# A change to a kernel

A Trainium2 kernel in raw Bass. Each change is traced through the code before it is run; then its result is given, and at the end why.

## The inputs

From the reference program:

~~~python
D_MODEL = 1024
BATCH = 1
SEQ = 256
DEPTH = 1
N_MEM = 256
SC_WIDTH = D_MODEL
SC_KERNEL = 3
CF_WIDTH = D_MODEL
CF_KERNEL = 31
XA_HEADS = 4
XA_HEAD_DIM = D_MODEL // XA_HEADS
PEER_HEADS = 8
PEER_NKEYS = 128
PEER_TOPK = 16
PEER_QDIM = 256
PEER_HALF = PEER_QDIM // 2
PEER_EXPERTS = PEER_NKEYS * PEER_NKEYS
PEER_CHUNK = 128
IN_COLS = 3 * SC_WIDTH + 2 * CF_WIDTH + 2 * D_MODEL
EPS = 1e-6
N_HEADS_A = 8
N_KV_A = 2
HEAD_DIM_A = 64
WINDOW = 128
BLOCK = 128
N_HEADS_B = 8
QK_NOPE = 64
QK_ROPE = 32
V_DIM_B = 64
Q_LORA = 256
KV_LORA = 128
ROPE_THETA = 10000.0
D_FF = 4 * D_MODEL
WIDTH_A = N_HEADS_A * HEAD_DIM_A
WIDTH_B = N_HEADS_B * V_DIM_B
KV_WIDTH_A = N_KV_A * HEAD_DIM_A
Q_HEAD_B = QK_NOPE + QK_ROPE
KV_HEAD_B = QK_NOPE + V_DIM_B
SPLITS = (D_MODEL, D_MODEL, WIDTH_A, KV_WIDTH_A, KV_WIDTH_A, Q_LORA, KV_LORA, QK_ROPE)
D_IN = int(sum(SPLITS))
SPLIT_IDX = tuple(int(i) for i in np.cumsum(SPLITS)[:-1])
_drawn_inputs = setup_inputs
def setup_inputs(seed=0):
    out = dict(first_inputs(seed))
    for name, value in second_inputs(seed + 1).items():
        if name != "x":
            out[name + "_2"] = value
    return out
def setup_inputs(seed=0):
    import zlib
    import numpy as np
    out = dict(_drawn_inputs(seed))
    spreads = {}
    factors = {'cf_b_pw1': 2.769,
     'cf_ln_g': 2.745,
     'cf_ln_b': 2.704,
     'norm_xa_g': 5.932,
     'norm_mem_g': 4.809,
     'q_a_norm_2': 7.439,
     'kv_a_norm_2': 4.657,
     'post_norm_mix_2': 3.743,
     'pre_norm_mlp_2': 12.825,
     'post_norm_mlp_2': 16.539,
     'sinks_2': 5.993}
    for name, (base, spread) in spreads.items():
        noise = np.random.default_rng([zlib.crc32(name.encode()), seed]).standard_normal(out[name].shape)
        drawn = base * np.exp(spread * noise) if base else spread * noise
        out[name] = __import__('jax').numpy.asarray(drawn.astype(out[name].dtype))
    for name, factor in factors.items():
        out[name] = (out[name] * factor).astype(out[name].dtype)
    return out
~~~

## The kernel

This version passes the check below. Parts that the changes do not touch are left out, as marked.

~~~python
from contextlib import ExitStack
import concourse.bass as bass
from concourse import mybir
F32, F32R, BF16 = mybir.dt.float32, mybir.dt.float32r, mybir.dt.bfloat16
I32, U32 = mybir.dt.int32, mybir.dt.uint32
ALU = mybir.AluOpType
ACT = mybir.ActivationFunctionType
AX = mybir.AxisListType.X
P = 128
SEQ = 256
D = 1024
DT = D // P
NC = SEQ // P
# ... lines 14 to 16 left out
PH, NKEYS, TOPK = 8, 128, 16
HA, HDA, KVA = 8, 64, 2
HB, NOPE, ROPE = 8, 64, 32
QHB, KVHB = NOPE + ROPE, 128
FF = 4096
RING, SLOT = 3, 2048
LEAD = 2
PAIRS = PH // 2
SEEN = 3 * P
ROWS_EARLY, ROWS_LATE = 5, 11
GROUP = 4
DIAGS = 8
LAST_GROUPS = ((0, 4), (4, 8), (8, 12), (12, 14), (14, 15), (15, 16))
FH = FF // P // 2
# ... lines 31 to 54 left out
def gate_tile(t):
    return ("ga", "gb")[t // DT], t % DT
def plan():
    p, split = [], {}
    def add(weight, blocks, name, per, engine, first=0):
        for n, b in enumerate(blocks):
            p.append((weight, b, [(name, first + n * per + j) for j in range(per)], engine))
    def other(name, n, engine, first=0):
        p.append((None, 0, [(name, first + i) for i in range(n)], engine))
    for b in range(4):
        add("w_in", [16 + b], "g", 2, "act", 2 * b)
        add("w_in", [12 + b], "a", 2, "dve", 2 * b)
    for b in range(4):
        add("w_in", [4 + b], "c", 2, "act", 2 * b)
        add("w_in", [8 + b], "x", 2, "dve", 2 * b)
        add("w_in", [b], "b", 2, "dve", 2 * b)
    add("w_in", range(20, 24), "gsc", 2, "act")
    add("w_in", range(24, 28), "gcf", 2, "act")
# ... lines 73 to 80 left out
    for pair in range(PAIRS):
        add("w_peer_q", [2 * pair, 2 * pair + 1], "pq", 2, "act", 4 * pair)
# ... lines 83 to 85 left out
    p.append(("w_in_2_tail", 0, [("ckv", 0), ("kr", 0)], "act"))
    add("w_in_2", [11], "cq", 2, "act")
    other("kv_square", 1, "act")
    p.append(("w_in_2", 10, [("ka", 0), ("va", 0), ("va", 1)], "act"))
# ... lines 90 to 93 left out
    for i in range(HA + HB + 3):
# ... lines 95 to 98 left out
        elif i == 1:
            p.append(("w_kv_b_2", 0, [("kn", h) for h in range(HB)], "act"))
        elif i == 2:
            other("vb", 4, "act")
        elif i == 3:
            other("krot", 1, "dve")
            p.append(("w_q_b_2", 0, [("qb", h) for h in range(HB // 2)], "act"))
        elif i == 4:
            other("qb", HB // 2, "act", HB // 2)
        elif i in ROTATED:
            other("qrot", 2, "dve", ROTATED[i])
        for t in GATE_TILES.get(i, ()):
            if t % 2 == 0:
                split[gate_tile(t + 1)] = "w_in_2", t // 2
                p.append(("w_in_2", t // 2, [gate_tile(t)], "act"))
            else:
                p.append((None, 0, [gate_tile(t)], "act"))
# ... lines 116 to 118 left out
    for half in range(2):
        add("w_up_2", range(8 * half, 8 * half + 8), "up", 2, "dve", FH * half)
        add("w_down_2", range(half, 16, 2), "down", 1, ("act", "dve")[half], 8 * half)
    return p, split
PLAN, SECOND_OF = plan()
LOADS = [(weight, b) for weight, b, _, _ in PLAN if weight]
LOAD_AT = {key: i for i, key in enumerate(LOADS)}
TILES = [(name, i, engine) for _, _, tiles, engine in PLAN for name, i in tiles]
TILE_AT = {(name, i): t for t, (name, i, _) in enumerate(TILES)}
LOAD_OF = {tile: LOAD_AT[weight, b] for weight, b, tiles, _ in PLAN if weight for tile in tiles}
LOAD_OF.update((tile, LOAD_AT[key]) for tile, key in SECOND_OF.items())
LAST_TILE = [max(TILE_AT[tile] for tile in LOAD_OF if LOAD_OF[tile] == i) for i in range(len(LOADS))]
FREE_ORDER = []
_seen = {"act": 0, "dve": 0}
for _, _, _e in TILES:
    _seen[_e] += 1
    FREE_ORDER.append((_e, _seen[_e]))
BEFORE_GATHERS = LOAD_OF["pq", 15]
DVE_BUSY = ([("w_in", b) for b in (*range(12), *range(20, 28))]
# ... lines 138 to 147 stand in the diff
    WHOLE_USE[_i] = 1 + sum(WHOLE_SLOT[_j] == _at for _j in WHOLE[:_n])
    OCCUPANT[_at] = _i
def slots_of(i):
    first = (i - (BEFORE_GATHERS - RING + 1)) % RING
    return i % RING, RING + 2 * first, RING + 2 * first + 1
LO_BY, HI_COUNT, RAW_COUNT = [], [], []
_seen = {"dve": 0, "pool": 0}
for _i in range(len(LOADS)):
    HI_COUNT.append(_i + 1 - sum(_j <= _i for _j in WHOLE))
    RAW_COUNT.append(sum(_j % RING == _i % RING and _j not in WHOLE for _j in range(_i + 1)))
    if _i in WHOLE:
        LO_BY.append(None)
        continue
    _e = "pool" if _i % 3 == 2 and _i not in BY_DVE or LOADS[_i] in DVE_BUSY else "dve"
    _seen[_e] += 1
    LO_BY.append((_e, _seen[_e]))
NORMS = [("mix", 8), ("mem", 8), ("ln_mean", 8), ("ln_var", 8), ("xa", 8), ("peer", 8), ("post_mix", 8), ("mlp", 8), ("post_mlp", 8)]
SQUARES = [(name, k) for name, k in NORMS if name != "ln_mean"]
ROOTS = [name for name, _ in NORMS if name != "ln_mean"]
NORM_AT = {name: i for i, (name, _) in enumerate(NORMS)}
NORMED = {}
_n = 0
for _name, _k in NORMS:
    if _name not in ("ln_mean", "xa", "mlp"):
        _n += _k
        NORMED[_name] = _n
SPLITS = {"h1": (8, 0, 0, None), "mem": (8, 1, 0, None), "sc": (8, 0, 0, ("gcf", 7)), "pw": (8, 1, 0, ("k", 7)),
          "merge": (8, 0, 0, ("sc", 7)), "xa": (8, 1, 0, ("pw", 7)), "o": (8, 0, 0, ("mix", 7)),
          "peer": (8, 1, 0, ("q", 7)), "oa": (4, 1, 0, ("qb", 7)), "ob": (4, 1, 4, ("qb", 7)),
          "wo": (8, 0, 0, ("gb", 7)), "mlp": (8, 1, 0, ("ob", 7)), "hid0": (FH, 2, 0, None),
          "hid1": (FH, 2, 0, ("down", 7))}
# ... lines 179 to 183 left out
SCALED = ("xa", "mlp")
# ... lines 185 to 191 left out
def two_blocks(nc, T):
    ctx = ExitStack()
    with ctx:
        def sem(name):
            return ctx.enter_context(nc.semaphore(name))
        def sb(name, words, dt=F32):
            return ctx.enter_context(nc.sbuf_tensor(name, [P, words], dt))
# ... lines 199 to 212 left out
        eps = sb("eps", 1)
# ... lines 214 to 229 left out
        sink_e = sb("sink_e", 2 * NC)
        row_all = sb("row_all", 2 * NC)
        row_inv = sb("row_inv", 2 * NC)
        def shared(*tensors):
            with ExitStack() as scope:
                return [scope.enter_context(nc.sbuf_tensor(name, [P, words], dt)) for name, words, dt in tensors]
        K2 = 2 * TOPK
        (rows_late,) = shared(("rows_late", ROWS_LATE * 2 * D, F32))
        raw = sb("raw", RING * SLOT)
        w_hi = sb("w_hi", RING * SLOT, F32R)
        w_lo = sb("w_lo", RING * SLOT, F32R)
        x_hi_b, x_lo_b = sb("x_hi_b", W, F32R), sb("x_lo_b", W, F32R)
        (rows_early, scores, q_peer, cand, top_v, top_i, top_f, fin_v, fin_i, part_i, part_f, pick, expert, gates,
         gsum, stage, pre, gel, weight) = shared(
            ("rows_early", ROWS_EARLY * 2 * D, F32), ("scores", NC * PAIRS * 4 * NKEYS, F32), ("q_peer", 8 * SEQ, F32),
            ("cand", 4 * NKEYS, F32), ("top_v", 2 * K2, F32), ("top_i", 2 * K2, U32), ("top_f", 2 * K2, F32),
# ... lines 246 to 251 stand in the diff
            ("sig", W, F32),
            ("cf_in", DT * CFW, F32),
            ("cx_in", DT * CXW, F32),
            ("c_buf", W, F32),
            ("cf_acc", W, F32), ("gate_sc", W, F32), ("gate_cf", W, F32))
        k_mem, v_mem, q_x, o_x, mem_raw = cf_in[:, 0:W], cx_in[:, 0:NC * D], c_buf, sig, cf_acc
        h_tok = squares
        square_gains, diag = h_norm[:, 0:D], h_norm[:, D:D + DIAGS * P]
# ... lines 260 to 266 left out
        def h_piece(c, k):
            return squares[:, c * D + k * P:c * D + (k + 1) * P]
# ... lines 269 to 272 left out
        late_places = list(range(RING))
        for load in range(BEFORE_GATHERS - RING + 1, BEFORE_GATHERS + 1):
            late_places += [RING + load % RING, 2 * RING + load % RING]
        late_places += [3 * RING, 3 * RING + 1]
        def expert_rows(k):
            if k < ROWS_EARLY:
                return rows_early[:, k * 2 * D:(k + 1) * 2 * D]
            at = late_places[k - ROWS_EARLY]
            return rows_late[:, at * 2 * D:(at + 1) * 2 * D]
        (gate_a, gate_b, q_a, k_a, v_a, c_q, c_kv, k_r, q_b, k_b, v_b, o_a, alibi) = shared(
            ("gate_a", W, F32), ("gate_b", W, F32), ("q_a", 4 * SEQ, F32), ("k_a", KVA * SEQ, F32),
            ("v_a", NC * P, F32), ("c_q", 2 * SEQ, F32), ("c_kv", SEQ, F32), ("k_r", SEQ, F32),
            ("q_b", HB * SEQ, F32), ("k_b", HB * SEQ, F32), ("v_b", NC * D, F32), ("o_a", 4 * SEQ, F32),
# ... lines 286 to 289 left out
        SEEN_BY = (slice(0, P), slice(P, SEEN))
        o_b = q_a
        (hid_hi, hid_lo, hid) = shared(("hid_hi", FH * SEQ, F32R), ("hid_lo", FH * SEQ, F32R), ("hid", 4 * SEQ, F32))
        x_hi.append(hid_hi)
        x_lo.append(hid_lo)
        psum = [ctx.enter_context(nc.psum_tensor(f"bank{i}", [P, 512], F32)) for i in range(8)]
        ACC = psum[0:4]
        STAT, SCORE, TRANS = psum[4], psum[5:7], (psum[7], psum[4])
        Y_ACC = [psum[5:7], (psum[4], psum[7])]
        H_STAT, X_STAT = psum[5], psum[6]
# ... lines 300 to 304 left out
        def k_of(name, lo=0, hi=None):
            at = CONST_AT[name]
            n = dict(CONSTS)[name]
            return const[:, at + lo:at + (n if hi is None else hi)]
# ... lines 309 to 313 left out
        raw_landed = [sem(f"raw_landed{i}") for i in range(RING)]
        whole_landed = [sem(f"whole_landed{i}") for i in range(SLOTS)]
# ... lines 316 to 328 left out
        acc_ready = sem("acc_ready")
# ... lines 330 to 362 left out
        rows_free = sem("rows_free")
# ... lines 364 to 386 left out
        def wait_tile(eng, name, i):
            eng.wait_ge(acc_ready, TILE_AT[name, i] + 1)
        def ring(buf, i):
            words = T[LOADS[i][0]].shape[2]
            return buf[:, (i % RING) * SLOT:(i % RING) * SLOT + words]
        def wait_halves_free(eng, i):
            if i >= RING and i - RING not in WHOLE:
                eng.wait_ge(acc_ready, LAST_TILE[i - RING] + 1)
            elif i - RING in WHOLE:
                eng.wait_ge(acc_ready, max(LAST_TILE[OCCUPANT[at]] for at in slots_of(i)[1:]) + 1)
        def w_lo_split(eng, api, i):
            eng.wait_ge(w_hi_ready, HI_COUNT[i])
            wait_halves_free(eng, i)
# ... lines 400 to 407 stand in the diff
            sp.dma_start(x_res[:].rearrange("p (t s) -> p t s", t=DT),
                         T["x_t"].rearrange("(t p) s -> p t s", p=P)).then_inc(x_landed, 16)
            def load(i):
                name, b = LOADS[i]
                if i >= RING and i - RING not in WHOLE:
                    engine, n = LO_BY[i - RING]
                    sp.wait_ge(w_lo_ready[engine], n)
                elif i - RING in WHOLE:
                    sp.wait_ge(acc_ready, LAST_TILE[OCCUPANT[i % RING]] + 1)
                sp.dma_start(ring(raw, i), T[name][b]).then_inc(raw_landed[i % RING], 16)
# ... lines 418 to 427 stand in the diff
            load(1)
            sp.dma_start(const[:], T["consts"]).then_inc(const_landed, 16)
            sp.dma_start(mem_raw.rearrange("p (t s) -> p t s", t=DT),
                         T["mem_t"].rearrange("(t p) s -> p t s", p=P)).then_inc(mem_landed, 16)
            sp.dma_start(pos_i, T["positions_2"].to_broadcast([P, SEQ])).then_inc(pos_landed, 16)
            sp.dma_start(pos_ci[:], T["positions_col"]).then_inc(pos_landed, 16)
            sp.dma_start(subkeys[:].rearrange("p (a n) -> p a n", a=2), T["subkeys_t"].rearrange("a c n -> c a n")).then_inc(subkeys_landed, 16)
            for i in range(2, BEFORE_GATHERS + 1):
                load(i)
            for i in WHOLE:
                load_whole(i)
            for i in range(WHOLE.stop, len(LOADS)):
                load(i)
            for half in range(2):
                tiles = slice(half * DT // 2, (half + 1) * DT // 2)
                sp.wait_ge(residual_added, DT + tiles.stop)
                sp.dma_start(T["out_t"].rearrange("(t p) s -> p t s", p=P)[:, tiles],
                             x_res[:].rearrange("p (t s) -> p t s", t=DT)[:, tiles]).then_inc(out_stored, 16)
            sp.wait_ge(out_stored, 32)
        @block.gpsimd
        def _(pool):
            g = nc.gpsimd
            g.memset(mean_d[:], 1.0 / D).then_inc(filled, 1)
# ... lines 451 to 456 left out
            g.memset(eps[:], EPS).then_inc(filled, 1)
            n_lo = [0]
            def subtract_to(last):
                while n_lo[0] <= min(last, len(LOADS) - 1):
                    if n_lo[0] not in WHOLE and LO_BY[n_lo[0]][0] == "pool":
# ... lines 462 to 464 left out
            def gathers(head, stage_at, first=False):
# ... lines 466 to 468 left out
                for k in range(TOPK):
                    if first:
                        if k == ROWS_EARLY:
                            for load in range(BEFORE_GATHERS - RING + 1, BEFORE_GATHERS + 1):
                                engine, n = LO_BY[load]
                                pool.wait_ge(w_lo_ready[engine], n)
                        elif k >= ROWS_EARLY + RING and (k - ROWS_EARLY - RING) % 2 == 0:
                            step = min((k - ROWS_EARLY - RING) // 2, RING - 1)
                            pool.wait_ge(acc_ready, LAST_TILE[BEFORE_GATHERS - RING + 1 + step] + 1)
                    else:
                        pool.wait_ge(rows_free, head * TOPK + (k + 1 - TOPK + DIAGS))
                        pool.sem_inc(slot_seen, 1)
                    g.indirect_dma_start(out=expert_rows(k), out_offset=None, in_=T["peer_uv"],
# ... lines 482 to 498 left out
            subtract_to(len(LOADS))
        @block.tensor
        def _(pe):
            tile = [0]
            def open_tile(name, i):
                t = tile[0]
                assert TILE_AT[name, i] == t, (name, i, t)
                if t >= 4:
                    engine, n = FREE_ORDER[t - 4]
                    pe.wait_ge(acc_freed[engine], n)
                tile[0] += 1
                return ACC[t % 4]
            def slot(name, b):
                i = LOAD_AT[name, b]
                engine, n = LO_BY[i]
                pe.wait_ge(w_lo_ready[engine], n)
                return ring(w_hi, i), ring(w_lo, i)
            def whole_slot(name, b):
                i = LOAD_AT[name, b]
                pe.wait_ge(whole_landed[WHOLE_SLOT[i]], 16 * WHOLE_USE[i])
                return whole(i)
            def linear_whole(name, which, wname, b, cols, lo=0, rows=P):
                w = whole_slot(wname, b)
                for j, i in enumerate(which):
                    out = open_tile(name, i)
                    for k in range(DT):
                        at = k * cols + lo + j * P
                        pe.wait_ge(h_ready, DT + k + 1)
                        mm = nc.tensor.matmul(by_chunk(out[0:rows, 0:SEQ]), w[:, at:at + rows], h_tile(k),
                                              start=(k == 0), stop=(k == DT - 1))
                    mm.then_inc(acc_ready, 1)
            def halves(x, k, cols=slice(0, SEQ)):
                _, pair, first, _ = SPLITS[x]
                pe.wait_ge(x_lo_ready, split_count(x, k))
                return ct(x_hi[pair], first + k)[:, cols], ct(x_lo[pair], first + k)[:, cols]
            def three(out, stationary, moving, first, last):
                (s_hi, s_lo), (m_hi, m_lo) = stationary, moving
                nc.tensor.matmul(out, s_hi, m_hi, start=first, stop=False)
                nc.tensor.matmul(out, s_hi, m_lo, start=False, stop=False)
                return nc.tensor.matmul(out, s_lo, m_hi, start=False, stop=last)
            def linear(name, which, wname, b, x, kt, cols, lo=0, rows=P, first_k=0, after=None):
                w = slot(wname, b)
                for j, i in enumerate(which):
                    out = open_tile(name, i)
                    for k in range(kt):
                        at = k * cols + lo + j * P
                        mm = three(out[0:rows, 0:SEQ], [half[:, at:at + rows] for half in w],
                                   halves(x, first_k + k), k == 0, k == kt - 1)
# ... lines 547 to 554 stand in the diff
                kt = NORMS[n][1]
                for k in range(kt) if only is None else only:
                    if k == 0 and n >= 1 and NORMS[n - 1][0] == "ln_mean":
                        pe.wait_ge(centred, DT)
                    elif k == 0 and n >= 1:
                        pe.wait_ge(rooted, ROOTS.index(NORMS[n - 1][0]) + 1)
                    ready(k)
                    mm = nc.tensor.matmul(STAT[:, 0:SEQ], ones[:], ct(src, k), start=(k == 0), stop=(k == kt - 1))
                    if k == kt - 1:
                        mm.then_inc(stat_ready, 1)
            def stat_sq(name, ones=mean_d, only=None):
                stat(name, lambda k: pe.wait_ge(squared, square_count(name, k)), squares, ones, only)
            def stat_after(name):
                def after(i):
                    if i >= 2:
                        stat_sq(name, only=[i - 2])
                    if i == DT - 1:
                        stat_sq(name, only=[i - 1, i])
                return after
            def attend_memory():
                for i in range(XH + 3):
                    if i < XH:
                        if i >= 2:
                            pe.wait_ge(s_exp, NC * (i - 1))
                        for c in range(NC):
                            for k in range(2):
                                mm = nc.tensor.matmul(ct(SCORE[i % 2], c), ct(q_x, 2 * i + k)[:, c * P:(c + 1) * P],
                                                      ct(k_mem, 2 * i + k), start=(k == 0), stop=(k == 1))
                        mm.then_inc(s_ready, 1)
                    if 2 <= i < XH + 2:
# ... lines 585 to 588 left out
                        for m in range(2):
                            for c in range(NC):
                                mm = nc.tensor.transpose(ct(TRANS[u % 2], m * NC + c, P),
                                                         ct(probs, u % 2, U2)[:, c * SEQ + m * P:c * SEQ + (m + 1) * P], ident)
                        mm.then_inc(pt_ready, 1)
                    if i >= 3:
                        u = i - 3
                        pe.wait_ge(pt_copied, u + 1)
                        out = open_tile("xpv", u)
                        for d in range(2):
                            for m in range(2):
                                at = m * D + u * XHD + d * P
                                mm = nc.tensor.matmul(ct(out, d), v_mem[:, at:at + P], ct(ct(probs_t, u % 2, U2), m),
                                                      start=(m == 0), stop=(m == 1))
                        mm.then_inc(acc_ready, 1)
            def scores(u):
# ... lines 605 to 614 left out
                for c in range(NC):
                    mm = nc.tensor.matmul(SCORE[u % 2][:, SEEN_BY[c]], q[:, c * P:(c + 1) * P], k[:, 0:(c + 1) * P],
                                          start=True, stop=True)
                mm.then_inc(s_ready, 1)
            def transpose_probs(u):
                pe.wait_ge(p_ready, u + 1)
                pe.wait_ge(pt_copied, u - 1)
                for n in range(3):
                    mm = nc.tensor.transpose(ct(TRANS[u % 2], n, P), ct(seen(probs, u), n, P), ident)
                mm.then_inc(pt_ready, 1)
            def sum_values(u):
# ... lines 626 to 628 left out
                out = open_tile(PV_TILES[kind], h)
                if kind == "a":
                    r = slice(HDA * (h % 2), HDA * (h % 2) + HDA)
                    values, row, at, width = v_a, P, (h // 4) * HDA, HDA
                else:
                    r = slice(NOPE * (h % 2), NOPE * (h % 2) + NOPE)
                    values, row, at, width = v_b, D, h * KVHB + NOPE, NOPE
                nc.tensor.matmul(out[r, 0:SEQ], values[:, at:at + width], pt[:, 0:SEQ], start=True, stop=False)
                nc.tensor.matmul(out[r, P:SEQ], values[:, row + at:row + at + width], pt[:, SEQ:SEEN],
                                 start=False, stop=True).then_inc(acc_ready, 1)
# ... lines 639 to 645 stand in the diff
            for b in range(4):
                for name, first in (("c", 4), ("x", 8), ("b", 0)):
                    linear(name, range(2 * b, 2 * b + 2), "w_in", first + b, "h1", DT, 256)
            for name, first in (("gsc", 20), ("gcf", 24)):
                for b in range(4):
                    linear(name, range(2 * b, 2 * b + 2), "w_in", first + b, "h1", DT, 256)
            for b in range(4):
                w = slot("w_kv", 4 + b)
                for c in range(NC):
                    out = open_tile("v", NC * b + c)
                    for k in range(DT):
                        mm = three(out[:, 0:256], halves("mem", k, slice(c * P, (c + 1) * P)),
                                   [half[:, k * 256:(k + 1) * 256] for half in w], k == 0, k == DT - 1)
                    mm.then_inc(acc_ready, 1)
            layer("k", "w_kv", "mem")
            stat("ln_mean", lambda k: pe.wait_ge(cf_ready, k + 1), cf_acc)
            for b in range(4):
                linear("sc", range(2 * b, 2 * b + 2), "sc_w_out", b, "sc", DT, 256)
                if b == 1:
                    stat_sq("ln_var")
            layer("pw", "cf_w_pw2", "pw")
            layer("mix", "w_mix_out", "merge", after=stat_after("xa"))
            layer("q", "w_q", "xa")
            wait_drained(pe, "q", 7)
            pe.wait_ge(const_landed, 16)
            attend_memory()
# ... lines 672 to 678 stand in the diff
                for c in range(NC):
                    out = open_tile("score", NC * pair + c)
                    for j in range(4):
                        mm = nc.tensor.matmul(out[:, j * P:(j + 1) * P], ct(q_peer, (4 * pair + j) % 8)[:, c * P:(c + 1) * P],
                                              subkeys[:, (j % 2) * NKEYS:(j % 2 + 1) * NKEYS], start=True, stop=True)
                    mm.then_inc(acc_ready, 1)
                for n in range(4 if pair == 0 else 0):
                    c, half = divmod(n, 2)
                    out = open_tile("htok", n)
                    for j in range(4):
                        mm = nc.tensor.transpose(out[:, j * P:(j + 1) * P],
                                                 ct(h_norm, 4 * half + j)[:, c * P:(c + 1) * P], ident)
                    mm.then_inc(acc_ready, 1)
            def bracket(c, start):
                for half in range(2):
                    mm = nc.tensor.matmul(Y_ACC[c][half][:, :], zeros[:], const[:, 0:512],
                                          start=start, stop=not start)
                return mm
            def add_rows(c, j, last=False):
                for k in range(TOPK):
                    pe.wait_ge(diag_ready, j * TOPK + (k + 1))
                    for t in range(DT):
                        mm = nc.tensor.matmul(ct(Y_ACC[c][t // 4], t % 4, P),
                                              expert_rows(k)[:, D + t * P:D + (t + 1) * P], ct(diag, k % DIAGS, P),
                                              start=False, stop=last and k == TOPK - 1 and t % 4 == 3)
                        if last and k == TOPK - 1 and t == DT // 2 - 1:
                            mm.then_inc(y_ready, 1)
                    mm.then_inc(y_ready if last and k == TOPK - 1 else rows_free, 1)
            def x_stats(c):
                pe.wait_ge(gains_spread, DT)
                for k in range(DT):
                    pe.wait_ge(x_squared, 2 * c + 1 + k // 4)
                    mm = nc.tensor.matmul(H_STAT[:, 0:P], ct(square_gains, k, P), h_piece(c, k),
                                          start=(k == 0), stop=(k == DT - 1))
                mm.then_inc(x_stat, 1)
                for k in range(DT):
                    mm = nc.tensor.matmul(X_STAT[:, 0:P], mean_d[:], h_piece(c, k), start=(k == 0), stop=(k == DT - 1))
                mm.then_inc(x_stat, 1)
            pe.sem_inc(rows_free, DIAGS)
            bracket(0, True)
            with pe.Fori(0, PH) as j:
# ... lines 720 to 722 left out
            add_rows(1, PH)
            add_rows(1, PH + 1)
            x_stats(0)
            with pe.Fori(PH + 2, 2 * PH - 1) as j:
                add_rows(1, j)
            add_rows(1, 2 * PH - 1, last=True)
# ... lines 729 to 731 left out
            def lora_stat(name, kt, ones, first):
                out = open_tile(name, 0)
                for k in range(kt):
                    pe.wait_ge(lora_squared, first + k + 1)
                    mm = nc.tensor.matmul(out[:, 0:SEQ], ones[:], ct(lora_squares, first + k),
                                          start=(k == 0), stop=(k == kt - 1))
                mm.then_inc(acc_ready, 1)
            def latent_keys():
                w = whole_slot("w_kv_b_2", 0)
                pe.wait_ge(lora_normed, 1)
                for h in range(HB):
                    out = open_tile("kn", h)
                    nc.tensor.matmul(out[0:NOPE, 0:SEQ], w[:, h * KVHB:h * KVHB + NOPE], c_kv[:],
                                     start=True, stop=True).then_inc(acc_ready, 1)
            def latent_values():
                w = whole_slot("w_kv_b_2", 0)
                for c in range(NC):
                    for part in range(2):
                        out = open_tile("vb", 2 * c + part)
                        nc.tensor.matmul(out[:, :], c_kv[:, c * P:(c + 1) * P], w[:, part * 512:(part + 1) * 512],
                                         start=True, stop=True).then_inc(acc_ready, 1)
            def latent_queries(heads):
                w = whole_slot("w_q_b_2", 0)
                for h in heads:
                    out = open_tile("qb", h)
                    for k in range(2):
                        pe.wait_ge(lora_normed, 2 + k)
                        at = k * HB * QHB + h * QHB
                        mm = nc.tensor.matmul(out[0:QHB, 0:SEQ], w[:, at:at + QHB], ct(c_q, k),
                                              start=(k == 0), stop=(k == 1))
                    mm.then_inc(acc_ready, 1)
            def beside_attention(i):
                if i == 0:
                    linear_whole("qa", range(2, 4), "w_in_2", 9, 256)
                elif i == 1:
                    latent_keys()
                elif i == 2:
                    latent_values()
                elif i == 3:
                    wait_drained(pe, "kr", 0)
                    out = open_tile("krot", 0)
                    nc.tensor.matmul(out[0:QHB, 0:SEQ], rot, k_r[NOPE:QHB, :], start=True, stop=True).then_inc(acc_ready, 1)
                    latent_queries(range(HB // 2))
                elif i == 4:
                    latent_queries(range(HB // 2, HB))
                elif i in ROTATED:
                    for h in (ROTATED[i], ROTATED[i] + 1):
                        out = open_tile("qrot", h)
                        wait_drained(pe, "qb", h)
                        nc.tensor.matmul(out[0:QHB, 0:SEQ], rot, ct(q_b, h)[NOPE:QHB, :],
                                         start=True, stop=True).then_inc(acc_ready, 1)
                for t in GATE_TILES.get(i, ()):
                    name, n = gate_tile(t)
                    linear_whole(name, [n], "w_in_2", t // 2, 256, lo=(t % 2) * P)
            linear_whole("ckv", range(1), "w_in_2_tail", 0, P + ROPE)
            linear_whole("kr", range(1), "w_in_2_tail", 0, P + ROPE, lo=P, rows=ROPE)
# ... lines 788 to 791 left out
            for c in range(NC):
                out = open_tile("va", c)
                for k in range(DT):
                    mm = nc.tensor.matmul(out[:, 0:P], h_piece(c, k), w[:, k * 256 + P:(k + 1) * 256],
                                          start=(k == 0), stop=(k == DT - 1))
                mm.then_inc(acc_ready, 1)
            lora_stat("q_square", 2, mean_q, 1)
            linear_whole("qa", range(2), "w_in_2", 8, 256)
            for i in range(HA + HB + 3):
                u = XH + i
                if i < HA + HB:
                    if i == 0:
                        wait_drained(pe, "qa", 0)
                    elif i == 2:
                        wait_drained(pe, "qa", 1)
                    elif i == 4:
                        wait_drained(pe, "qa", 3)
                    elif i >= HA:
# ... lines 810 to 812 left out
                    scores(u)
                if 2 <= i < HA + HB + 2:
                    transpose_probs(u - 2)
                if i >= 3:
                    sum_values(u - 3)
                beside_attention(i)
            for name, wname in (("oa", "w_o_a_2"), ("ob", "w_o_b_2")):
                for b in range(2):
                    linear(name, range(4 * b, 4 * b + 4), wname, b, name, 4, 512)
# ... lines 822 to 830 stand in the diff
            assert tile[0] == len(TILES)
        @block.scalar
        def _(act):
            s = nc.scalar
            def square(name, ready, src):
                for k in range(dict(NORMS)[name]):
                    square_tile(name, k, ready, src)
            def square_tile(name, k, ready, src):
# ... lines 839 to 842 left out
            def split_hi(x, k, ready, src, **scale):
                _, pair, first, reader = SPLITS[x]
                if reader is not None and k == 0:
                    act.wait_ge(acc_ready, TILE_AT[reader] + 1)
# ... lines 847 to 852 left out
            def ahead(name, i):
                if (name, i) in LOAD_OF:
                    at = LOAD_OF[name, i]
                    if at not in WHOLE:
                        round_to(min(at + LEAD, BEFORE_GATHERS) if at <= BEFORE_GATHERS else at + LEAD)
            def round_to(last):
                while n_hi[0] <= min(last, len(LOADS) - 1):
                    i = n_hi[0]
                    n_hi[0] += 1
                    if i in WHOLE:
                        continue
                    act.wait_ge(raw_landed[i % RING], 16 * RAW_COUNT[i])
                    wait_halves_free(act, i)
                    s.activation(ring(w_hi, i), ring(raw, i), ACT.Copy).then_inc(w_hi_ready, 1)
            def normed_tile(norm_name):
                first = NORMED[norm_name] - dict(NORMS)[norm_name]
# ... lines 869 to 871 left out
            def root(name):
                act.wait_ge(stat_ready, NORM_AT[name] + 1)
                n = ROOTS.index(name)
                if n:
                    if ROOTS[n - 1] in SCALED:
                        wait_drained(act, {"xa": "q", "mlp": "up"}[ROOTS[n - 1]], 0)
                    else:
                        act.wait_ge(normed, NORMED[ROOTS[n - 1]])
                s.activation(root_buf[:], STAT[:, 0:SEQ], ACT.Sqrt, bias=eps[:, 0:1]).then_inc(rooted, 1)
            def drain(name, i, out, func=ACT.Copy, width=SEQ, bias=None, rows=slice(0, P)):
                ahead(name, i)
                wait_tile(act, name, i)
                more = {} if bias is None else {"bias": bias}
# ... lines 885 to 901 left out
            def exponents(u):
                kind, h = UNITS[u]
                act.wait_ge(s_front, u + 1)
                for c in range(NC):
# ... lines 906 to 909 left out
                    if kind == "a":
                        s.activation(sink_e[:, at:at + 1], v("sinks_2", h), ACT.Exp,
# ... lines 912 to 930 left out
            split_all("h1", normed_tile("mix"), h_norm)
            round_to(1)
            for b in range(4):
# ... lines 934 to 939 left out
                elif b == 1:
                    root("mem")
                elif b == 2:
# ... lines 943 to 955 left out
            for b in range(4):
                for c in range(NC):
                    i = NC * b + c
                    drain("v", i, v_mem[:, c * D + b * 256:c * D + (b + 1) * 256], width=256)
# ... lines 960 to 964 left out
            for b in range(2):
                ahead("sc", 2 * b)
            root("ln_var")
            for i in range(8):
                normed_tile("ln_var")(i)
                s.activation(ct(cf_acc, i), ct(sig, i), ACT.Sigmoid, bias=v("cf_ln_b", i)).then_inc(ln_sig, 1)
                if i % 2:
                    split_hi("pw", i - 1, lambda k: act.wait_ge(ln_out, k + 1), ct(sig, i - 1))
# ... lines 973 to 978 stand in the diff
                split_hi("merge", i, lambda k: act.wait_ge(merged, k + 1), ct(gate_sc, i))
            for i in range(8):
                ahead("mix", i)
                square_tile("xa", i, drained_tile("mix"), x_res)
                split_hi("xa", i, lambda k: None, ct(x_res, i), scale=v("norm_xa_g", i))
            root("xa")
            for i in range(8):
# ... lines 986 to 991 stand in the diff
            root("peer")
            split_all("peer", normed_tile("peer"), h_norm)
            def exp_gates(p):
                act.wait_ge(gates_in, p + 1)
                at = gates[:, bass.ds(p * K2, K2)]
                s.activation(at, at, ACT.Exp).then_inc(gates_exp, 1)
            for pair in range(PAIRS):
                for i in range(4 * pair, 4 * pair + 4):
                    drain("pq", i, ct(q_peer, i % 8))
# ... lines 1001 to 1006 left out
            def head(g_, side, groups=None):
                for q, (lo, hi) in enumerate(groups or [(at, at + GROUP) for at in range(0, TOPK, GROUP)]):
                    act.wait_ge(dotted, g_ * TOPK + hi)
                    s.activation(gel[:, lo:hi], pre[:, side * TOPK + lo:side * TOPK + hi], ACT.Gelu).then_inc(gelu_done, 1)
                    act.wait_ge(weight_ready, g_ * (TOPK // GROUP) + (q + 1))
                    for k in range(lo, hi):
                        act.wait_ge(rows_free, g_ * TOPK + (k + 1))
                        s.activation(ct(diag, k % DIAGS, P), ident, ACT.Copy,
                                     scale=weight[:, side * TOPK + k:side * TOPK + k + 1]).then_inc(diag_ready, 1)
            def square_x(c):
                for half in range(2):
                    act.wait_ge(y_added, 2 * c + half + 1)
                    s.activation(squares[:, c * D + half * 512:c * D + (half + 1) * 512].rearrange("p (t s) -> p t s", t=4),
                                 x_half(c, half), ACT.Square).then_inc(x_squared, 1)
            def root_of_h(c):
# ... lines 1022 to 1024 left out
                s.activation(pos_row[:, 0:P], H_STAT[:, 0:P], ACT.Sqrt, bias=eps_squared[:, 0:1]).then_inc(x_rooted, 1)
            def root_of_x(c):
                act.wait_ge(x_stat, 2 * c + 2)
                s.activation(pos_row[:, P:2 * P], X_STAT[:, 0:P], ACT.Sqrt, bias=eps[:, 0:1]).then_inc(x_rooted, 1)
# ... lines 1029 to 1032 left out
            head(PH, 0)
            exp_gates(PAIRS + 1)
            square_x(0)
            head(PH + 1, 1)
# ... lines 1037 to 1042 left out
            head(NC * PH - 2, 0)
            head(NC * PH - 1, 1, LAST_GROUPS)
            s.activation(sink_e[:, 0:1], eps[:, 0:1], ACT.Sqrt)
# ... lines 1046 to 1051 left out
            def root_of_lora(name):
                wait_tile(act, name, 0)
                s.activation(root_buf[:], acc(name, 0), ACT.Sqrt, bias=eps[:, 0:1]).then_inc(acc_freed["act"], 1)
# ... lines 1055 to 1075 left out
            def beside_attention(i):
# ... lines 1077 to 1079 left out
                elif i == 1:
# ... lines 1081 to 1083 left out
                elif i == 2:
                    for c in range(NC):
                        for half in range(2):
                            drain("vb", 2 * c + half, v_b[:, c * D + half * 512:c * D + (half + 1) * 512], width=512)
                elif i in (3, 4):
# ... lines 1089 to 1100 left out
                if i == 15:
                    round_to(LOAD_OF["oa", 0])
                elif i == 18:
# ... lines 1104 to 1109 left out
                    normalise(u - 1)
                if 2 <= i < HA + HB + 2:
                    copy_transposed(u - 2)
                beside_attention(i)
            split_all("ob", drained_tile("bpv", lambda k: 2 * k + 1), o_b)
            for name, gate in (("ga", gate_a), ("gb", gate_b)):
                wait_drained(act, name, DT - 1)
                for half in range(2):
# ... lines 1118 to 1123 stand in the diff
                ahead("ob", i)
                split_hi("wo", i, lambda k: act.wait_ge(merged, DT + k + 1), ct(gate_a, i))
            for i in range(8):
                drain("wo", i, ct(h_norm, i))
                square_tile("post_mix", i, drained_tile("wo"), h_norm)
            root("post_mix")
            for i in range(DT):
                split_hi("mlp", i, lambda k: act.wait_ge(residual_added, k + 1), ct(x_res, i),
                         scale=v("pre_norm_mlp_2", i))
                square_tile("mlp", i, lambda k: None, x_res)
            root("mlp")
            for half in range(2):
                for i in range(FH):
                    ahead("up", FH * half + i)
                    split_hi(f"hid{half}", i, lambda k: act.wait_ge(hid_ready, FH * half + k + 1), ct(hid, i % 4))
# ... lines 1139 to 1146 left out
        def _(dve):
            w_ = nc.vector
            def link(ins, s=None):
                dve.wait_ge(*done(ins, dve_step if s is None else s))
            def rstd_of(name, to=None):
                dve.wait_ge(rooted, ROOTS.index(name) + 1)
                link(w_.reciprocal(rstd[:] if to is None else to, root_buf[:]))
            def norm(name, src, gain, dst, by=None):
                rstd_of(name, by)
                for i in range(NORMS[NORM_AT[name]][1]):
                    tok = done(w_.scalar_tensor_tensor(out=ct(dst, i), in0=ct(src, i), scalar=v(gain, i),
                                                       in1=rstd[:] if by is None else by,
                                                       op0=ALU.mult, op1=ALU.mult), normed)
                dve.wait_ge(*tok)
            def split_lo(x, k, src, gain=None):
                _, pair, first, reader = SPLITS[x]
                if reader is not None and k == 0:
                    dve.wait_ge(acc_ready, TILE_AT[reader] + 1)
                dve.wait_ge(x_hi_ready, split_count(x, k))
                out, hi = ct(x_lo[pair], first + k), ct(x_hi[pair], first + k).bitcast(F32)
                if gain is None:
# ... lines 1168 to 1185 left out
            def ahead(name, i):
                if (name, i) in LOAD_OF:
                    at = LOAD_OF[name, i]
                    if at not in WHOLE:
                        subtract_to(min(at + LEAD, BEFORE_GATHERS) if at <= BEFORE_GATHERS else at + LEAD)
            def subtract_to(last):
                while n_lo[0] <= min(last, len(LOADS) - 1):
                    if n_lo[0] not in WHOLE and LO_BY[n_lo[0]][0] == "dve":
# ... lines 1194 to 1199 left out
            norm_split("mix", x_res, "norm_mix_g", h_norm, "h1")
# ... lines 1201 to 1224 left out
            for i in range(8):
# ... lines 1226 to 1233 left out
                elif i == 5:
                    split_all("mem", mem_raw)
                elif i == 6:
# ... lines 1237 to 1296 left out
            def gate_short(which):
                for i in which:
# ... lines 1299 to 1325 left out
            def residual(name, scaled_for=None):
                for i in range(8):
# ... lines 1328 to 1330 left out
                    if scaled_for is not None and i:
                        split_lo(scaled_for[0], i - 1, ct(x_res, i - 1), scaled_for[1])
                dve.wait_ge(*token)
                if scaled_for is not None:
# ... lines 1335 to 1382 left out
            def inverse_sums(u):
# ... lines 1384 to 1387 left out
                if kind == "a":
                    dve.wait_ge(s_sink, NC * (u - XH + 1))
                    link(w_.tensor_tensor(row_all[:, both], row_sum[:, both], sink_e[:, both], ALU.add))
# ... lines 1391 to 1402 left out
            norm_split("peer", x_res, "norm_peer_g", h_norm, "peer")
            def top16(rows, step):
# ... lines 1405 to 1410 left out
                for call in calls:
                    for n, row in enumerate(rows):
                        if last[n] is not None:
# ... lines 1414 to 1429 left out
            def choose(p):
# ... lines 1431 to 1463 left out
                if not choose_links:
                    choose_links.append(made[0])
# ... lines 1466 to 1478 left out
            for i in range(0, 8, 2):
                ahead("pq", i)
# ... lines 1481 to 1483 left out
            for i in range(8, 16, 2):
                ahead("pq", i)
            wait_drained(dve, "htok", 3)
            def products(g_, c, side, pieces=(), last=False):
                pieces = iter(pieces)
                def weigh(q, lo, hi):
                    dve.wait_ge(gelu_done, g_ * (TOPK // GROUP) + (q + 1))
                    w_.tensor_tensor(weight[:, side * TOPK + lo:side * TOPK + hi], gel[:, lo:hi],
                                     gates[:, bass.ds(g_ * TOPK + lo, hi - lo)], ALU.mult).then_inc(weight_ready, 1)
                for k in range(TOPK):
                    dve.wait_ge(rows_landed[k], g_ * 16 + 16)
                    row = expert_rows(k)[:, 0:D]
                    w_.scalar_tensor_tensor(out=row, in0=row, scalar=1.0, in1=h_tok[:, c * D:(c + 1) * D],
                                            op0=ALU.mult, op1=ALU.mult,
                                            accum_out=pre[:, side * TOPK + k:side * TOPK + k + 1]).then_inc(dotted, 1)
                    if last:
                        for q, (lo, hi) in enumerate(LAST_GROUPS):
                            if k == hi - 1:
                                weigh(q, lo, hi)
# ... lines 1503 to 1517 left out
            def spread_gains():
# ... lines 1519 to 1521 left out
                link(w_.tensor_scalar(gain_square[:], gain_square[:], EPS, 1.0 / D, ALU.add, ALU.mult))
# ... lines 1523 to 1638 left out
            for half in range(2):
                x = f"hid{half}"
                for i in range(FH):
# ... lines 1642 to 1644 left out
                    wait_tile(dve, "up", FH * half + i)
                    if i >= 4:
                        dve.wait_ge(x_lo_ready, split_count(x, i - 4))
                    elif half:
                        dve.wait_ge(x_lo_ready, split_count("hid0", FH - 1))
                    dve.wait_ge(*freed(w_.scalar_tensor_tensor(out=turns[:], in0=acc("up", FH * half + i), scalar=0.0,
# ... lines 1651 to 1677 left out
    half = ROPE // 2
# ... lines 1679 to 1686 left out
def kernel(**inputs):
# ... lines 1688 to 1719 left out
    T = {name: nc.dram_tensor(name + "_dram", x.shape, mybir.dt.from_np(x.dtype), kind="ExternalInput").ap()
         for name, x in arrays.items()}
    T["out_t"] = nc.dram_tensor("out_dram", (D, SEQ), F32, kind="ExternalOutput").ap()
# ... lines 1723 to 1725 left out
~~~

## The check

Each version is built for the chip and then run in the instruction-level simulator with its race detector on. The run must end, and the outputs must be finite and agree with the reference within bounds. A version can fail by a data race, a semaphore race, a deadlock, NaN or inf, wrong values, a read of memory that it has not written, or a refusal by the build. The simulator fills memory that was never written with NaN and refuses most reads of bytes that still belong to an earlier tile. The race detector takes semaphore waits and drains, with what follows from them, as order. Queue order serves between TensorE's matmuls and transposes, except in the row-tile case below; on another engine it does not order a compute instruction's write after an earlier compute instruction's read, whatever the distance. It also counts as data races, when nothing orders them, two engines on one PSUM bank and 32-partition quadrant, reads included; two matmuls from different row tiles of one tiling mode into one bank and quadrant; and two Pool instructions in which different Q7 cores both read or both write the same 16 partitions, the cores being counted from each operand's start partition. A wait on an engine's compute instruction covers its earlier compute instructions. Most reads of SBUF or PSUM bytes last written under another tensor's name are refused, padding included.

## Change 1, to the kernel above

~~~diff
--- before.py
+++ after.py
@@ -138,10 +138,10 @@
             + [("w_kv", b) for b in range(4, 8)] + [("cf_w_pw2", b) for b in range(2)]
             + [("w_peer_q", b) for b in range(2, 6)]
             )
-BY_DVE = range(LOAD_OF["pq", 12], LOAD_OF["gb", 7])
+BY_DVE = range(LOAD_OF["pq", 12], LOAD_OF["up", 6])
 WHOLE = range(BEFORE_GATHERS + 1, LOAD_OF["gb", 7] + 1)
-SLOTS = 9
-WHOLE_SLOT = dict(zip(WHOLE, [*range(SLOTS), 0, 1, 2, 7, 8, 6]))
+SLOTS = 11
+WHOLE_SLOT = dict(zip(WHOLE, [*range(SLOTS - 2), 0, 1, 2, 9, 10, 8]))
 OCCUPANT, WHOLE_USE = {}, {}
 for _n, _i in enumerate(WHOLE):
     _at = WHOLE_SLOT[_i]
@@ -246,6 +246,7 @@
             ("fin_v", K2, F32), ("fin_i", K2, U32), ("part_i", K2, U32), ("part_f", K2, F32), ("pick", 2 * K2, F32),
             ("expert", NC * P, U32), ("gates", NC * P, F32), ("gsum", 4, F32), ("stage", 2 * TOPK, U32),
             ("pre", 2 * TOPK, F32), ("gel", TOPK, F32), ("weight", 2 * TOPK, F32))
+        (spare,) = shared(("spare", 2 * SLOT, F32))
         x_hi = [sb("x_hi_a", W, F32R), x_hi_b]
         x_lo = [sb("x_lo_a", W, F32R), x_lo_b]
         (sig, cf_in, cx_in, c_buf, cf_acc, gate_sc, gate_cf) = shared(
@@ -400,8 +401,10 @@
             api.tensor_tensor(ring(w_lo, i), ring(raw, i), ring(w_hi, i).bitcast(F32),
                               ALU.subtract).then_inc(w_lo_ready[LO_BY[i][0]], 1)
         def whole(i):
-            at = late_places[WHOLE_SLOT[i]] * 2 * D
-            return rows_late[:, at:at + T[LOADS[i][0]].shape[2]]
+            at, words = WHOLE_SLOT[i], T[LOADS[i][0]].shape[2]
+            if at >= SLOTS - 2:
+                return spare[:, (at - SLOTS + 2) * SLOT:(at - SLOTS + 2) * SLOT + words]
+            return rows_late[:, late_places[at] * 2 * D:late_places[at] * 2 * D + words]
         block = ctx.enter_context(nc.Block())
         @block.sync
         def _(sp):
@@ -418,10 +421,10 @@
             def load_whole(i):
                 name, b = LOADS[i]
                 n, at = i - WHOLE[0], WHOLE_SLOT[i]
-                if n < SLOTS:
-                    sp.wait_ge(rows_free, NC * PH * TOPK - TOPK + DIAGS + ROWS_EARLY + max(n + 1, RING))
+                if WHOLE_USE[i] > 1:
+                    sp.wait_ge(acc_ready, LAST_TILE[WHOLE[at]] + 1)
                 else:
-                    sp.wait_ge(acc_ready, LAST_TILE[WHOLE[at]] + 1)
+                    sp.wait_ge(rows_free, NC * PH * TOPK - TOPK + DIAGS + ROWS_EARLY + min(max(n + 1, RING), SLOTS))
                 sp.dma_start(whole(i), T[name][b]).then_inc(whole_landed[at], 16)
             sp.dma_start(vec[:], T["vecs"]).then_inc(vec_landed, 16)
             load(0)
@@ -547,8 +550,25 @@
                     mm.then_inc(acc_ready, 1)
                     if after is not None:
                         after(i)
+            def linear_wide(name, which, wname, b, x, beside=lambda k: None):
+                outs = []
+                for j, i in enumerate(which):
+                    w = slot(wname, b + j // 2)
+                    outs.append((open_tile(name, i), w, j % 2 * P))
+                for k in range(DT):
+                    moving = halves(x, k)
+                    for out, w, lo in outs:
+                        at = k * 256 + lo
+                        mm = three(out[:, 0:SEQ], [half[:, at:at + P] for half in w], moving, k == 0, k == DT - 1)
+                        if k == DT - 1:
+                            mm.then_inc(acc_ready, 1)
+                    beside(k)
             def layer(name, wname, x, after=None):
-                for b in range(4):
+                linear_wide(name, range(2), wname, 0, x)
+                if after is not None:
+                    for i in range(2):
+                        after(i)
+                for b in range(1, 4):
                     linear(name, range(2 * b, 2 * b + 2), wname, b, x, DT, 256, after=after)
             def stat(name, ready, src=squares, ones=mean_d, only=None):
                 n = NORM_AT[name]
@@ -639,7 +659,10 @@
             pe.wait_ge(filled, 6)
             stat_sq("mix")
             for b in range(4):
-                linear("g", range(2 * b, 2 * b + 2), "w_in", 16 + b, "h1", DT, 256)
+                if b == 0:
+                    linear_wide("g", range(2), "w_in", 16, "h1")
+                else:
+                    linear("g", range(2 * b, 2 * b + 2), "w_in", 16 + b, "h1", DT, 256)
                 linear("a", range(2 * b, 2 * b + 2), "w_in", 12 + b, "h1", DT, 256)
                 if b == 1:
                     stat_sq("mem")
@@ -672,7 +695,10 @@
             layer("xo", "w_xo", "o", after=stat_after("peer"))
             for pair in range(PAIRS):
                 for b in (2 * pair, 2 * pair + 1):
-                    linear("pq", range(2 * b, 2 * b + 2), "w_peer_q", b, "peer", DT, 256)
+                    if b == 0:
+                        linear_wide("pq", range(2), "w_peer_q", 0, "peer")
+                    else:
+                        linear("pq", range(2 * b, 2 * b + 2), "w_peer_q", b, "peer", DT, 256)
                 if pair == 0:
                     pe.wait_ge(subkeys_landed, 16)
                 wait_drained(pe, "pq", 4 * pair + 3)
@@ -822,9 +848,12 @@
             layer("wo", "w_out_2", "wo", after=stat_after("post_mix"))
             for half in range(2):
                 for b in range(8):
-                    if (half, b) == (0, 1):
-                        stat_sq("mlp")
-                    linear("up", range(FH * half + 2 * b, FH * half + 2 * b + 2), "w_up_2", 8 * half + b, "mlp", DT, 256)
+                    if (half, b) == (0, 0):
+                        linear_wide("up", range(3), "w_up_2", 0, "mlp", beside=lambda k: stat_sq("mlp", only=[k]))
+                    elif (half, b) == (0, 1):
+                        linear("up", [3], "w_up_2", 1, "mlp", DT, 256, lo=P)
+                    else:
+                        linear("up", range(FH * half + 2 * b, FH * half + 2 * b + 2), "w_up_2", 8 * half + b, "mlp", DT, 256)
                 for b in range(8):
                     linear("down", [8 * half + b], "w_down_2", 2 * b + half, f"hid{half}", FH, P,
                            after=None if half == 0 else lambda i: stat_after("post_mlp")(i - 8))
@@ -973,6 +1002,7 @@
                     split_hi("pw", i, lambda k: act.wait_ge(ln_out, k + 1), ct(sig, i))
                 if i == 3:
                     ahead("sc", 4)
+            s.activation(sink_e[:, 0:1], eps[:, 0:1], ACT.Sqrt)
             ahead("sc", 6)
             for i in range(8):
                 ahead("pw", i)
@@ -986,6 +1016,7 @@
                 ahead("q", i)
             softmax_memory()
             split_all("o", drained_tile("xpv", lambda k: k // 2), o_x)
+            s.activation(sink_e[:, 0:1], eps[:, 0:1], ACT.Sqrt)
             for i in range(8):
                 ahead("xo", i)
                 square_tile("peer", i, drained_tile("xo"), x_res)
@@ -1118,6 +1149,7 @@
                     at = ct(gate, half, 4 * SEQ)
                     s.activation(at, at, ACT.Sigmoid).then_inc(gates_open, 1)
                     ahead("oa", 4)
+            s.activation(sink_e[:, 0:1], eps[:, 0:1], ACT.Sqrt)
             for i in range(8):
                 ahead("oa", i)
             for i in range(8):
~~~

### Trace

1. The diff, hunk by hunk.
- `BY_DVE` now ends at `LOAD_OF["up", 6]`, so `LO_BY` changes for the loads oa..up block 2. `SLOTS` goes from 9 to 11, with a new `WHOLE_SLOT` list.
- A new tensor `spare`, 2*SLOT words, is allocated through `shared` just before `x_hi_a`.
- `whole(i)` maps slots 9 and 10 to `spare`.
- `load_whole` now selects its wait by `WHOLE_USE`, and the `rows_free` threshold gains a `min(..., SLOTS)`.
- `linear_wide` is added. `layer` uses it for block 0, and so do g, pq and up.
- For up, three tiles are open at once, with the mlp statistic beside them in STAT (bank 4).
- ACT gains three dummy `Sqrt` activations writing `sink_e[:, 0:1]`.

2. Where does `spare` lie? `shared` releases its scope on return, so `spare` starts right after `x_lo_b`, where `rows_early` starts and where `x_hi_a` and `x_lo_a` then start. It is 4096 words. `rows_early` is 5 rows of 2048 words, so `spare` covers rows k=0 and k=1. With one [P, SEQ] piece per feature tile, W is 8*256 = 2048, so `spare` also covers exactly `x_hi_a` and `x_lo_a`. The later `shared` groups are allocated behind those two `sb` tensors and do not meet it.

3. Could a pair 0 operand be live while `spare` holds weights? Pair 0 users are h1, sc, merge, o and then wo. The wo entry is `(8, 0, 0, ("gb", 7))`, and both `split_hi` and `split_lo` wait `acc_ready >= TILE_AT["gb", 7] + 1` at k=0. Matmuls complete in issue order, so by then every whole-weight tile has been read. oa and ob use pair 1. No overwrite there.

4. Slot assignment. WHOLE holds the tail, w_in_2 11, 10, 8, 9, w_kv_b_2, w_q_b_2 and eight gate blocks: 15 loads. The new list is [0..8, 0, 1, 2, 9, 10, 8], also 15 entries. So n=0..8 take slots 0..8 with use 1; n=9, 10, 11 take slots 0, 1, 2 with use 2; n=12 takes slot 9 with use 1; n=13 takes slot 10 with use 1; n=14 takes slot 8 with use 2. For a second use, `WHOLE[at]` is the first occupant, since the first nine are in order. Waiting on its `LAST_TILE` is the right reader for slots 0, 1, 2 and 8.

5. What do n=12 and n=13 wait for? `WHOLE_USE[i] > 1` is false, so the else arm runs: `sp.wait_ge(rows_free, NC * PH * TOPK - TOPK + DIAGS + ROWS_EARLY + min(max(n + 1, RING), SLOTS))`.
With NC=2, PH=8, TOPK=16, DIAGS=8, ROWS_EARLY=5:
- n=0: 256 - 16 + 8 + 5 + 3 = 256.
- n=8: 253 + 9 = 262.
- n=12: max(13, 3) = 13, min with 11 gives 11, so 253 + 11 = 264.
- n=13: the same, 264.

6. Can `rows_free` reach 264? The printed increments are all on PE. `pe.sem_inc(rows_free, DIAGS)` gives 8. In `add_rows` each k ends with `mm.then_inc(y_ready if last and k == TOPK - 1 else rows_free, 1)`: 16 per head, except that the head with `last=True` gives 15 because its last row signals `y_ready`. The heads are `Fori(0, PH)`, then PH, PH+1, `Fori(PH + 2, 2 * PH - 1)`, and `add_rows(1, 2 * PH - 1, last=True)`: 8 + 1 + 1 + 5 + 1 = 16 heads. The sum is 8 + 15*16 + 15 = 263. The body of the first Fori (720 to 722) and lines 729 to 731 are left out; the former must supply chunk 0's eight heads for the row counts to agree with ACT's and the gathers' waits.

7. Check of that count against the passing thresholds. ACT's largest wait is `g_ * TOPK + (k + 1)` = 256, the gathers' largest is 15*16 + (16 - 16 + 8) = 248, and the old `load_whole` maximum was 262. All are at or below 263, so none needs the last row on this semaphore. The new value 264 is the first to ask for it. The rows behind `spare`, k=0 and 1, would be free at 8 + 240 + 2 = 250, so the number is also far above what the memory needs.

8. What follows from a wait at 264? SP runs its queue in order, so it stops at the n=12 load, the sixth of the eight gate blocks. `whole_landed[9]` never rises. PE reaches that gate tile in `linear_whole`, where `whole_slot` waits `whole_landed[9] >= 16`, and stops. ACT and DVE wait for gate tiles, and the loads of oa, ob and wo stand behind SP. Nothing later on a stopped queue can raise `rows_free`. This is a permanent hang on every schedule, unless an unseen line adds an increment.

9. `linear_wide` banks. ACC is t % 4, and at most three consecutive tiles are open, so the banks differ and `start=True` in one clears no bits of another; the Trainium skill's PSUM page limits the clearing to one bank and its quadrants. STAT is bank 4, also distinct. `acc_ready` rises at k=7 in tile order.

10. Up indices. j=0 and 1 use block 0 at lo 0 and 128; j=2 uses block 1 at lo 0; then `linear("up", [3], ..., lo=P)` uses block 1's other half. Ring depth 3 holds both blocks. Could block 1's low half come only after the mlp root, which now needs this very loop? ACT's `drain("wo", 6)` rounds up to block 1. On DVE the calls before the up loop are left out, so this possible cycle stays unjudged.

11. `after(0)` and `after(1)` do nothing for i < 2, so issuing them late is harmless. Opening tile 1 before tile 0 ends asks only for the drain of an older tile, t-3.

12. Dummy roots. `sink_e` and `eps` are SBUF F32, legal on ACT. The first two precede any sink use, and the same instruction is already issued before attention. The third follows the exponents of all units; DVE's reads of `sink_e` column 0 belong to the earlier A heads 0, 2, 4 and 6, whose normalised outputs ACT has already waited on through later drains of bpv.

13. Weighing. The firmest finding is step 6: the threshold 264 against a final count of 263, which SP meets on every schedule. The possible cycle of step 10 would come later. No data race or stale read precedes the stall in the printed lines. The forecast is a hang of SP at the slot 9 load, with PE held on `whole_landed[9]`; the remaining doubt is a left-out increment of `rows_free`.

Verdict before the run: it deadlocks (chance of passing: 7 in 100).

### Result

The version deadlocked.

~~~text
DeadlockException: Deadlock detected!
simulate(): machine quiescent with 7 timeline(s) still parked — deadlock:
  The program has branches, so an instruction said to be still to come may never run.
  Core 0: SP is stuck at I-209 (DMACopy, kernel.py:428): rows_free (Sem178) is 263 and must be >= 264. Everything found on this core that adds to it has run; PE I-6167 (Matmult, kernel.py:727) is the last in program order.
  Core 0: PL is stuck at I-847 (EventSemaphore, just before kernel.py:401): w_hi_ready (Sem114) is 64 and must be >= 78. ACT I-11148 (Activation, kernel.py:895) would add 1, but comes 2 instructions after I-11145, where ACT is stuck; 39 more instructions would add to it.
  Core 0: DVE is stuck at I-14430 (TensorCopy, kernel.py:1430): acc_ready (Sem128) is 209 and must be >= 211. PE I-6864 (Matmult, kernel.py:530) would add 1, but comes 8 instructions after I-6849, where PE is stuck; 80 more instructions would add to it.
  Core 0: ACT is stuck at I-11145 (Activation, kernel.py:914): acc_ready (Sem128) is 209 and must be >= 210. PE I-6864 (Matmult, kernel.py:530) would add 1, but comes 8 instructions after I-6849, where PE is stuck; 80 more instructions would add to it.
  Core 0: PE is stuck at I-6849 (EventSemaphore, just before kernel.py:530): whole_landed9 (Sem112) is 0 and must be >= 16. SP I-209 (DMACopy, kernel.py:428) would add 16, but SP is stuck at it.
~~~

## Trying a fix

Steps 5, 6 and 8 found this fault: SP is stuck at `rows_free` 263 of 264, and PE at `whole_landed9`, 0 of 16. The cap `SLOTS` counts the two `spare` slots as late rows; nine are late, so the cap must be `SLOTS - 2`.

~~~diff
--- before.py
+++ after.py
@@ -425,5 +425,5 @@
                     sp.wait_ge(acc_ready, LAST_TILE[WHOLE[at]] + 1)
                 else:
-                    sp.wait_ge(rows_free, NC * PH * TOPK - TOPK + DIAGS + ROWS_EARLY + min(max(n + 1, RING), SLOTS))
+                    sp.wait_ge(rows_free, NC * PH * TOPK - TOPK + DIAGS + ROWS_EARLY + min(max(n + 1, RING), SLOTS - 2))
                 sp.dma_start(whole(i), T[name][b]).then_inc(whole_landed[at], 16)
             sp.dma_start(vec[:], T["vecs"]).then_inc(vec_landed, 16)
~~~

The loads into slots 9 and 10 now wait for 262, which the count of 263 reaches. That also covers rows 0 and 1 under `spare`, free at 250. The first nine thresholds stay the same, and no memory or semaphore is added. The risk is a fault hidden until now: the three-tile `up` loop needs block 1 split before the mlp root, and DVE's preparation for it likely stands in left-out lines. Chance of passing: 88 in 100.

The patched version passed the check.

The run confirms that 262 is reachable and that the wide `up` loop ends, so the fault the forecast feared did not show; the patched version was not run on a chip. The patch cures the fault and gives up no overlap or part of the change, since SP has already waited for the same 262 at n=8. The printed lines show no second place to mend. No run tested the dummy `Sqrt` hunks or the wide loops alone.

## Why change 1 failed

A wait for at least a count must not ask for more than the sum of all its increments. The rule is plain arithmetic on the code, and the diverted last row is what lowers the sum. Before the change the `rows_free` arm ran only for `n < SLOTS` with `SLOTS` at 9, so its term never passed 9.

A chip would hang as well, since the Trainium skill's page on debugging hangs names unsatisfiable semaphore waits as a cause. Not run on a chip.

The trace in hindsight. The forecast was right. Step 6 decided it, set against step 5's threshold. Steps 5 to 8 recount correctly.

Step 6 rested on the left-out body of the first Fori for chunk 0's heads, and the 263 in the message settles that. Step 8 did not mention Pool, which is parked behind ACT.

Step 10 left a possible cycle around the mlp statistic open. The patched version keeps that loop and ends, so it is no deadlock.

Step 12's closing of the third dummy `Sqrt` leaned on left-out lines: DVE's read of `sink_e` in `inverse_sums` is printed, but the columns it takes and the waits that order ACT behind it are not. The patched version carries the same write without a race being reported.

To carry over. When a change adds slots to a cumulative semaphore threshold, sum every increment of that semaphore to the end, leaving out a last one diverted to another semaphore, and compare that total with the largest new wait.
